# A change to a kernel

A Trainium2 kernel in raw Bass. Each change is traced through the code before it is run; then its result is given, and at the end why.

## The inputs

From the reference program:

~~~python
D_MODEL = 1024
BATCH = 1
SEQ = 512
DEPTH = 2
HEAD_DIM = 64
N_HEADS = D_MODEL // HEAD_DIM
N_KV_HEADS = 4
GRID_W = 64
NA_ROWS_MAX = 8
NA_COLS = 16
WINDOW = 128
BLOCK = 128
N_BUCKETS = 32
MAX_EXACT = 8
MAX_DISTANCE = 128
D_FF = 4 * D_MODEL
N_MIXERS = 2
N_A_LAYERS = (DEPTH + 1) // 2
N_B_LAYERS = DEPTH // 2
EPS = 1e-6
kernel_name = "hybrid_natten_swa_sqrelu_encoder"
_drawn_inputs = setup_inputs
def setup_inputs(seed: int = 0) -> dict:
    key = jax.random.key(seed)
    ks = jax.random.split(key, 14)
    f32 = jnp.float32
    D = D_MODEL
    kvd = N_KV_HEADS * HEAD_DIM
    res_scale = (2 * DEPTH) ** -0.5
    return {
        "x": jax.random.normal(ks[0], (BATCH, SEQ, D), f32),
        "mix_norm": 1.0 + 0.01 * jax.random.normal(ks[1], (DEPTH, D), f32),
        "mlp_norm": 1.0 + 0.01 * jax.random.normal(ks[2], (DEPTH, D), f32),
        "final_norm": 1.0 + 0.01 * jax.random.normal(ks[3], (D,), f32),
        "na_w_qkv": jax.random.normal(ks[4], (N_A_LAYERS, D, 3 * D), f32) * D ** -0.5,
        "na_rpb": 0.1 * jax.random.normal(ks[5], (N_A_LAYERS, N_HEADS, 2 * NA_ROWS_MAX - 1, 2 * NA_COLS - 1), f32),
        "na_w_o": jax.random.normal(ks[6], (N_A_LAYERS, D, D), f32) * D ** -0.5 * res_scale,
        "swa_w_qkv": jax.random.normal(ks[7], (N_B_LAYERS, D, D + 2 * kvd), f32) * D ** -0.5,
        "swa_sinks": 0.5 * jax.random.normal(ks[8], (N_B_LAYERS, N_HEADS), f32),
        "swa_w_o": jax.random.normal(ks[9], (N_B_LAYERS, D, D), f32) * D ** -0.5 * res_scale,
        "t5_rel_table": 0.1 * jax.random.normal(ks[10], (N_BUCKETS, N_HEADS), f32),
        "mlp_w_in": jax.random.normal(ks[11], (DEPTH, D, D_FF), f32) * D ** -0.5,
        "mlp_w_out": jax.random.normal(ks[12], (DEPTH, D_FF, D), f32) * D_FF ** -0.5 * res_scale,
    }
def setup_inputs(seed=0):
    import zlib
    import numpy as np
    out = dict(_drawn_inputs(seed))
    spreads = {}
    factors = {'mix_norm': 8.0,
     'mlp_norm': 6.749,
     'final_norm': 36.432,
     'na_rpb': 7.66,
     'swa_sinks': 8.0,
     't5_rel_table': 33.43}
    for name, (base, spread) in spreads.items():
        noise = np.random.default_rng([zlib.crc32(name.encode()), seed]).standard_normal(out[name].shape)
        drawn = base * np.exp(spread * noise) if base else spread * noise
        out[name] = __import__('jax').numpy.asarray(drawn.astype(out[name].dtype))
    for name, factor in factors.items():
        out[name] = (out[name] * factor).astype(out[name].dtype)
    return out
~~~

## The kernel

This version passes the check below. Parts that the changes do not touch are left out, as marked.

~~~python
import numpy as np
from contextlib import ExitStack
import concourse.bass as bass
from concourse import mybir
F32 = mybir.dt.float32
F32R = mybir.dt.float32r
ALU = mybir.AluOpType
ACT = mybir.ActivationFunctionType
P = 128
D, SEQ, FF = 1024, 512, 4096
HD, HEADS, KV = 64, 16, 4
ROWS, COLS = 8, 64
NA_COLS = 16
KT = D // P
PAIRS = HEADS // 2
QT = SEQ // P
BLOCKS = 8
CHUNK = BLOCKS * P
HALF = FF // 2 // P
EPS = 1e-6
LOWEST = -3.0e38
QC = COLS // QT
# ... lines 23 to 26 left out
RPB_R, RPB_C = 2 * ROWS - 1, 2 * NA_COLS - 1
PITCH = 64
BIAS_RUN = (ROWS - 1) * PITCH + BIASC
SW_FIRST = [0, 4, 1, 2, 3, 5]
SW_BLOCKS = [(0, 2), (0, 3), (1, 3), (2, 2)]
# ... lines 32 to 34 left out
UNIT = 6 * P
CH_NA, CH_NAO, CH_MLP0 = 0, 24, 32
CH_SW, CH_SWO, CH_MLP1 = 96, 108, 116
CHUNKS = 180
GR_NA, GR_NAO, GR_MLP0, GR_SW, GR_SWO, GR_MLP1 = 0, 24, 32, 80, 92, 100
# ... lines 40 to 45 left out
NA_EARLY = [(0, 8), (8, 14), (14, 20)]
SPLIT_AFTER = {0: 5, 2: 6, 4: 7, 6: 8, 7: 9}
UNITS_NA = 2 * PAIRS
TI_NA, TI_MLP0, TI_SW, TI_MLP1 = 0, 16, 48, 58
NORMS = 5
class At:
    def __init__(self, a, b=0, i=None):
        self.a, self.b, self.i = a, b, i
    def __add__(self, n):
        return At(self.a + n, self.b, self.i)
    def __mul__(self, n):
        return At(self.a * n, self.b * n, self.i)
    @property
    def v(self):
        return self.a if self.i is None or self.b == 0 else self.i * self.b + self.a
    @property
    def half(self):
        return At(self.a // 2, self.b // 2, self.i)
    @property
    def odd(self):
# ... lines 66 to 71 stand in the diff
            return ctx.enter_context(nc.sbuf_tensor(name, shape, dt))
        def sem(name):
            return ctx.enter_context(nc.semaphore(name))
        x = sb("x_res", [P, KT, SEQ])
# ... lines 76 to 78 left out
        u_hi, u_lo = sb("u_hi", [P, HALF, SEQ], F32R), sb("u_lo", [P, HALF, SEQ], F32R)
        k_hi, k_lo = sb("k_hi", [P, 2, SEQ], F32R), sb("k_lo", [P, 2, SEQ], F32R)
        v_parts = sb("v_parts", [P, 8, 2, 2, HD], F32R)
        v_quarters = v_parts[:].rearrange("p n h t d -> p n (h t) d")
        v_hi, v_lo = v_quarters[:, :, 0:4:3, :], v_quarters[:, :, 1:3, :]
        o_raw, o_tok = sb("o_raw", [P, 2, 2, HD]), sb("o_tok", [P, 2, 2, HD])
        pt_parts = sb("pt_parts", [P, 2, 8, P], F32R)
        pt_hi, pt_lo = pt_parts[:, 0, :, :], pt_parts[:, 1, :, :]
        bias = sb("bias_pairs", [P, 2, 2, ROWS * PITCH])
        probs = sb("probs", [P, 2 * UNIT])
        vT = sb("vT", [P, SEQ])
# ... lines 90 to 97 left out
        ident, ones = sb("ident", [P, P]), sb("ones", [P, P])
# ... lines 99 to 103 left out
        nmax, rsum = sb("nmax", [P, 2, QT]), sb("rsum", [P, 2, QT])
        esink, rden = sb("esink", [P, 2, QT]), sb("rden", [P, 2, 2, 2, 1])
# ... lines 106 to 108 left out
        acc = [ctx.enter_context(nc.psum_tensor(f"acc{n}", [P, SEQ], F32)) for n in range(2)]
        s_ps = ctx.enter_context(nc.psum_tensor("s_ps", [P, 2, 512], F32))
        pt_ps = ctx.enter_context(nc.psum_tensor("pt_ps", [P, 8, P], F32))
        om_ps = ctx.enter_context(nc.psum_tensor("om_ps", [P, 2, QT, P], F32))
        o_ps, misc_ps = om_ps[:, 0, :, :], om_ps[:, 1, :, :]
# ... lines 114 to 117 left out
        na_bias_landed = [sem("na_bias_landed0"), sem("na_bias_landed1")]
        t5_bias_landed = [sem("t5_bias_landed0"), sem("t5_bias_landed1")]
        y_stored, sinks_placed, rpb_reversed = sem("y_stored"), sem("sinks_placed"), sem("rpb_reversed")
        filled, pool_filled, ident_made = sem("filled"), sem("pool_filled"), sem("ident_made")
        t5_product, t5_cleared, t5_made = sem("t5_product"), sem("t5_cleared"), sem("t5_made")
        nsink_made = sem("nsink_made")
        w_hi_made, w_split, w_used = sem("w_hi_made"), sem("w_split"), sem("w_used")
        acc_taken = sem("acc_taken")
        early_done = sem("early_done")
        squared, tile_hi, tile_split = sem("squared"), sem("tile_hi"), sem("tile_split")
        x_prepared, h_split, sq_cleared = sem("x_prepared"), sem("h_split"), sem("sq_cleared")
        keys_doubled = sem("keys_doubled")
        idle_made, h_low, first_hi = sem("idle_made"), sem("h_low"), sem("first_hi")
        first_rstd_done, first_rstd_made = sem("first_rstd_done"), sem("first_rstd_made")
        stat_done, std_made, rstd_made = sem("stat_done"), sem("std_made"), sem("rstd_made")
# ... lines 133 to 139 stand in the diff
        first_logits, first_queries_hi = sem("first_logits"), sem("first_queries_hi")
        o_hi_made, o_split = sem("o_hi_made"), sem("o_split")
        y_made = sem("y_made")
        last_rstd_done = sem("last_rstd_done")
        half_tokens = [slice(0, SEQ // 2), slice(SEQ // 2, SEQ)]
# ... lines 145 to 149 left out
        def f32(ap):
            return ap.bitcast(F32)
# ... lines 152 to 161 left out
        def flat(t):
            return t.rearrange("p a b -> p (a b)")
        def rpb_rows(heads, r):
            first = rpb_dram[heads, 1 + PITCH * r:]
# ... lines 166 to 171 left out
        TOP, BOTTOM = slice(0, HD), slice(HD, P)
        na_probs = probs[:, 0:QT * ROWS * WC].rearrange("p (j n) -> p j n", j=QT)
        HEAD_ROWS = (TOP, BOTTOM)
# ... lines 175 to 180 left out
        def sw_probs(n, hh):
            blocks = SW_BLOCKS[n][1]
            at = (n % 2) * UNIT + blocks * P * hh
            return probs[:, at:at + blocks * P]
        def first_square(k):
            return probs[:, SEQ * (k % 3):SEQ * (k % 3 + 1)]
        def half_tiles(t, g):
# ... lines 188 to 193 stand in the diff
            return misc_ps if g else o_ps
        def sw_unit(p, n):
            return p * 4 + (UNITS_NA + n)
        block = ctx.enter_context(nc.Block())
        @block.sync
        def _(sp):
            def load_weights(c, place=None):
# ... lines 201 to 206 stand in the diff
            sp.dma_start(rpb_in[:], rpb).then_inc(rpb_landed, 16)
            load_weights(At(1))
            for k in range(2, KT):
                sp.dma_start(x[:, k, :], xT[k]).then_inc(x_landed[k], 16)
            load_weights(At(2))
            load_weights(At(3))
            with sp.Fori(2, CH_SW // 2) as i:
                for n in range(2):
# ... lines 215 to 221 stand in the diff
                sp.wait_ge(y_made, k + 1)
                sp.dma_start(out[k][:, half_tokens[0]], x[:, k, half_tokens[0]]).then_inc(y_stored, 16)
            for k in range(0, KT, 2):
                sp.wait_ge(y_made, KT + k + 2)
                sp.dma_start(out[k:k + 2, :, half_tokens[1]].rearrange("k p t -> p k t"),
                             x[:, k:k + 2, half_tokens[1]]).then_inc(y_stored, 16)
            sp.wait_ge(y_stored, 16 * (KT + KT // 2))
        @block.gpsimd
        def _(pool):
            nc.gpsimd.memset(rpb_pad[:], 0.0).then_inc(pool_filled, 1)
            nc.gpsimd.memset(ident[:], 0.0).then_inc(pool_filled, 1)
# ... lines 233 to 237 left out
            first = PITCH - NA_COLS - RPB_C
# ... lines 239 to 248 left out
            def masked_bias(pair, g):
# ... lines 250 to 253 left out
                for i in range(4):
                    rows, j = bias_rows(pair.odd, i // 2), 2 * g + i % 2
# ... lines 256 to 259 left out
            def split_weights(c):
                pool.wait_ge(w_hi_made, c + 1)
                pool.wait_ge(w_split, c)
                nc.gpsimd.tensor_tensor(w_lo[:, c % 2, :], w_raw[:, c % 2, :], f32(w_hi[:, c % 2, :]),
                                        ALU.subtract).then_inc(w_split, 1)
            def load_t5_bias(pair):
                heads = bass.ds((pair * 2).v, 2)
                for a in range(P // QC):
                    at = P - QC - QC * a
# ... lines 269 to 317 left out
        def _(pe):
# ... lines 319 to 326 left out
            def part(c, g, tile, ks, k0=0, first=True, last=True, taken=False, bank=None, weights=None):
                hi, lo = weights or (w_hi[:, c.odd, :], w_lo[:, c.odd, :])
                bank = acc[g.odd][:] if bank is None else bank
# ... lines 330 to 340 left out
            def early_part(ch, gr, heads_before, start, stop):
                heads = 0
                for n in range(start, stop):
                    (g, k), c, b = EARLY_BLOCKS[n], n // BLOCKS, slice(n % BLOCKS * P, (n % BLOCKS + 1) * P)
                    if n % BLOCKS == 0:
                        pe.wait_ge(w_split, ch + c + 1)
                    if k == 0 and g < 2:
                        pe.wait_ge(acc_taken, gr + g - 1)
                    if k == 0 and g == 2:
                        pe.wait_ge(logits_made, UNITS_NA + (4 * PAIRS if heads_before else 0))
                    if 2 * (k + 1) > heads:
                        heads = 2 * (k + 1)
                        pe.wait_ge(o_split, heads_before + heads)
                    bank = acc[g][:] if g < 2 else s_ps[:, g - 2, :]
                    odd = (ch + c) % 2
                    ins = product(bank, (w_hi[:, odd, b], w_lo[:, odd, b]), u_tile(k), k == 0, k == KT - 1)
                    if n % BLOCKS == BLOCKS - 1:
                        ins.then_inc(w_used, 1)
                    elif k == KT - 1:
                        ins.then_inc(early_done, 1)
# ... lines 361 to 397 left out
            def head_products(dst, queries, keys):
                parts = (((u_hi, k_hi), True, False), ((u_hi, k_lo), False, False), ((u_lo, k_hi), False, True))
# ... lines 400 to 414 left out
            def na_transpose(p, g):
                unit = p * 2 + g
                pe.wait_ge(probs_made, (unit + 1).v)
                if unit.a >= 1:
                    pe.wait_ge(pt_split, unit.v)
                for j in range(QT):
                    for b in range(2):
# ... lines 422 to 445 stand in the diff
                unit = p * 2 + g
                pe.wait_ge(pt_split, (unit + 1).v)
                pe.wait_ge(v_split, (p * 2 + 2).v)
# ... lines 449 to 456 left out
                ins.then_inc(pv_done, 1)
# ... lines 458 to 466 left out
            def na_step(m, dense=True):
                p, c, g = m + -1, m * 3 + CH_NA, m * 3 + GR_NA
                def dense_part(n, first=0, last=KT):
                    if dense:
                        part(c + n, g + n, h_tile, ALL[first:last])
                    else:
                        start, stop = NA_EARLY[n]
                        early_part(CH_NAO, GR_NAO, 0, start + first, min(start + last, stop))
# ... lines 475 to 481 left out
                na_scores(p, 1)
                dense_part(1)
                na_values(p, 0)
# ... lines 485 to 495 stand in the diff
                                     stop=True).then_inc(t5_product, 1)
                early_part(ch, gr, heads_before, LAST_OUT, len(EARLY_BLOCKS))
                for n in range(2):
                    pe.wait_ge(acc_taken, gr + n + 1)
                    part(At(ch + EARLY + n), At(gr + EARLY + n), u_tile, ALL, taken=True)
                for n in range(2, 4):
                    part(At(ch + EARLY + n), At(gr + EARLY + n), u_tile, ALL)
            def last_group(split):
                pe.wait_ge(tile_split, split + HALF)
                for n, t in enumerate(half_tokens):
                    pe.wait_ge(acc_taken, LAST_G + n - 1)
                    bank = acc[1 - n][:, t]
                    for c in range(2):
                        if n == 0:
                            pe.wait_ge(w_split, CHUNKS - 1 + c)
# ... lines 511 to 565 left out
            def sw_scores(p, n):
                if n == 0:
                    first = p.a == 0 and p.b == 0
                    pe.wait_ge(tile_split, TI_SW + 2 if first else (p + (TI_SW + 3)).v)
                    pe.wait_ge(keys_doubled, 2 if first else 4)
                pe.wait_ge(logits_made, sw_unit(p, n).v)
                kb, nb = SW_BLOCKS[n]
                for hh in range(2):
                    queries, keys = q_stack(p.odd, hh)[:, P * n:P * (n + 1)], slice(P * kb, P * (kb + nb))
                    nc.tensor.matmul(s_ps[:, hh, 0:nb * P], queries, k_stack_hi(p.odd, hh)[:, keys], start=True, stop=False)
                    ins = nc.tensor.matmul(s_ps[:, hh, 0:nb * P], queries, k_stack_lo(p.odd, hh)[:, keys], start=False,
                                           stop=True)
                ins.then_inc(scores_done, 1)
            def sw_transpose(p, n):
# ... lines 580 to 600 stand in the diff
                    pe.wait_ge(v_split, UNITS_NA + 1)
                transpose_v([vT[:, b * P:(b + 1) * P] for b in range(QT)])
            def sw_step(m, before=True, last=None):
                p, c, g = m + -1, m + (CH_SW + 4), m + (GR_SW + 4)
                def dense_part(n):
                    if last == 8:
                        early_part(CH_SWO, GR_SWO, HEADS, n + 4, n + 5)
                    elif n < 4:
                        part(c, g, h_tile, [4 + n])
                    elif last == 7:
                        early_part(CH_SWO, GR_SWO, HEADS, n - 4, n - 3)
                    else:
                        part(c + 1, g + 1, h_tile, [n - 4])
# ... lines 614 to 629 stand in the diff
            pe.wait_ge(ident_made, 1)
            first_groups()
            na_step(At(1))
            with pe.Fori(0, 3) as i:
# ... lines 634 to 640 stand in the diff
            part(At(CH_SW + 2), At(GR_SW + 2), h_tile, ALL)
            part(At(CH_SW + 3), At(GR_SW + 3), h_tile, range(4))
            sw_v_blocks(0)
            part(At(CH_SW + 3), At(GR_SW + 3), h_tile, range(4, 8))
            part(At(CH_SW + 4), At(GR_SW + 4), h_tile, ALL)
# ... lines 646 to 649 left out
            pe.wait_ge(v_split, UNITS_NA + 2)
            sw_step(At(1), before=False)
            with pe.Fori(0, 2) as i:
                for n in range(2):
                    sw_step(At(2 + n, 2, i))
            sw_step(At(6))
# ... lines 656 to 666 stand in the diff
            def split_weights(c):
                if c.a >= 2:
                    act.wait_ge(w_used, (c + -1).v)
                act.wait_ge(w_landed[c.odd], ((c.half + 1) * 16).v)
                nc.scalar.copy(w_hi[:, c.odd, :], w_raw[:, c.odd, :]).then_inc(w_hi_made, 1)
# ... lines 672 to 681 left out
            def gain_of(n, k):
                at = k + KT * n
# ... lines 684 to 704 left out
            def tile_high(g, e, dst, square=None, order=None):
# ... lines 706 to 710 left out
                if order is not None:
                    dst, src = order[0](dst), order[1](src)
                nc.scalar.copy(dst, src).then_inc(tile_hi, 1)
            def queries_high(m):
                first = m.a == 0 and m.b == 0
                act.wait_ge(acc_taken, GR_SW + 2 if first else (m + (GR_SW + 5)).v)
                src = scaled[:, 1 if first else m.odd, :]
                nc.scalar.copy(q_stack(m.odd, 0)[TOP, :], src[TOP, :]).then_inc(first_queries_hi, 1)
                nc.scalar.copy(q_stack(m.odd, 1)[BOTTOM, :], src[BOTTOM, :]).then_inc(tile_hi, 1)
# ... lines 720 to 726 left out
            def v_high(batch, dst):
                act.wait_ge(vt_done, (batch + 1).v)
                nc.scalar.copy(dst, misc_ps[:].rearrange("p n (h d) -> p n h d", h=2)).then_inc(v_hi_made, 1)
# ... lines 730 to 732 left out
            def pt_high(unit, blocks):
                act.wait_ge(pt_done, (unit + 1).v)
                nc.scalar.copy(pt_hi[:, 0:blocks, :], pt_ps[:, 0:blocks, :]).then_inc(pt_hi_made, 1)
# ... lines 736 to 787 left out
            def output_projection(ch, gr, norm):
                split_weights(At(ch + EARLY))
                for k in range(KT):
                    prepare_x(norm, At(k), lambda: act.wait_ge(acc_taken, gr + k + 1))
                    if k in SPLIT_AFTER:
                        split_weights(At(ch + SPLIT_AFTER[k]))
                load_sqrt()
# ... lines 795 to 841 left out
            def sw_exp(p, n, hh):
# ... lines 843 to 845 left out
                else:
                    act.wait_ge(logits_made, (sw_unit(p, n) + 1).v)
# ... lines 848 to 850 left out
            def sw_sinks(p, g):
                if g == 0:
                    act.wait_ge(sinks_placed, (p + 1).v)
                for hh in range(2):
                    s = slice(2 * hh, 2 * hh + 2)
# ... lines 856 to 882 stand in the diff
            split_weights(At(0))
            act.wait_ge(gain_landed, 16)
            for k in range(KT):
# ... lines 886 to 902 left out
            deviation(2)
            split_weights(At(CH_SW + 2))
            keys_high(0)
# ... lines 906 to 916 stand in the diff
                    sw_step(At(2 + n, 2, i))
            sw_step(At(8), dense=False)
            sw_pt_high(At(7), 3)
            sw_o_high(At(7), 0)
# ... lines 921 to 925 left out
        def _(dve):
            def split_weights(c):
                dve.wait_ge(w_hi_made, (c + 1).v)
                nc.vector.tensor_tensor(w_lo[:, c.odd, :], w_raw[:, c.odd, :], f32(w_hi[:, c.odd, :]),
                                        ALU.subtract).then_inc(w_split, 1)
            def clear_squares(n):
                nc.vector.memset(sqsum[:], 0.0).then_inc(sq_cleared, 1)
            def finish_x(n, k):
# ... lines 934 to 942 left out
                nc.vector.tensor_tensor(sqsum[:], sqsum[:], probs[:, SEQ * k.odd:SEQ * (k.odd + 1)],
                                        ALU.add).then_inc(h_split, 1)
            def reciprocal_deviation(n):
                dve.wait_ge(std_made, n + 1)
                nc.vector.reciprocal(rstd[:], rstd[:]).then_inc(rstd_made, 1)
                dve.wait_ge(rstd_made, n + 1)
            def scale(c, g, dst, factor, op=ALU.mult, order=lambda t: t, bank=None):
                bank = acc[g.odd][:] if bank is None else bank
                dve.wait_ge(w_used, (c + 1).v)
                nc.vector.scalar_tensor_tensor(out=dst, in0=order(bank), scalar=factor,
                                               in1=order(rstd[:]), op0=op, op1=ALU.mult).then_inc(acc_taken, 1)
            def scale_tile(c, g, e, factor, op=ALU.mult):
                if e.a >= 2:
                    dve.wait_ge(tile_split, (e + -1).v)
                scale(c, g, scaled[:, e.odd, :], factor, op)
            def tile_low(e, dst, hi, order=(lambda t: t, lambda t: t)):
# ... lines 959 to 982 stand in the diff
                nc.vector.reciprocal(dens_of(rden, g), rsum[:, g, :]).then_inc(den_made, 1)
            def na_o_sum(p, g):
                unit = p * 2 + g
                dve.wait_ge(pv_done, (unit + 1).v)
                dve.wait_ge(o_shifted, (unit + 1).v)
                if unit.a >= 1:
                    dve.wait_ge(o_split, unit.v)
                nc.vector.tensor_tensor(o_t[TOP, :, :], om_ps[TOP, :, 0, :], o_far[TOP, :, :], ALU.add)
                nc.vector.tensor_tensor(o_t[BOTTOM, :, :], om_ps[BOTTOM, :, 3, :], o_far[BOTTOM, :, :],
                                        ALU.add).then_inc(o_added, 1)
                dve.wait_ge(o_added, (unit + 1).v)
                nc.vector.tensor_tensor(o_t[TOP, :, :], om_ps[TOP, :, 1, :], o_t[TOP, :, :], ALU.add)
                nc.vector.tensor_tensor(o_t[BOTTOM, :, :], om_ps[BOTTOM, :, 2, :], o_t[BOTTOM, :, :],
                                        ALU.add).then_inc(o_summed, 1)
# ... lines 997 to 1028 left out
            def first_tiles():
# ... lines 1030 to 1032 left out
                nc.vector.reciprocal(first_std[:], first_std[:]).then_inc(rstd_made, 1)
# ... lines 1034 to 1040 left out
            def na_step(m, dense=True, before=True):
                p, c, g = m + -1, m * 3 + CH_NA, m * 3 + GR_NA
                na_logits(p, 0)
                if not before:
                    split_weights(c + 1)
                else:
                    na_o_sum(p + -1, 1)
# ... lines 1048 to 1060 stand in the diff
                    tile_low(e, u_lo[:, 8 + m.odd, :], u_hi[:, 8 + m.odd, :], (in_tiles, by_tile))
                    e = m * 2 + (TI_NA + 1)
                    scale_tile(c + 1, g + 1, e, 1.0)
                    split_weights(c + 3)
# ... lines 1065 to 1076 left out
            def add_early(ch, done_before, k):
# ... lines 1078 to 1081 left out
                bank = acc[k][:] if k < 2 else s_ps[:, k - 2, :]
                nc.vector.tensor_tensor(x[:, k, :], bank, x[:, k, :], ALU.add).then_inc(acc_taken, 1)
            def output_projection(ch, gr, norm):
                def add(k):
                    if k < EARLY:
                        add_early(ch, 0 if norm == 1 else EARLY - 1, k)
                    else:
                        add_to_x(At(ch + k), At(gr + k), At(k))
                split_weights(At(ch + EARLY))
                add(0)
                for k in range(KT):
                    if k < EARLY - 1:
                        add(k + 1)
                    elif k >= EARLY:
                        add(k)
                    finish_x(norm, At(k))
                    if k in SPLIT_AFTER:
                        split_weights(At(ch + SPLIT_AFTER[k]))
            def last_norm():
                def add(n):
# ... lines 1102 to 1105 left out
                def reciprocal(n):
                    dve.wait_ge(std_made, NORMS + n)
                    nc.vector.reciprocal(last_std[:, n, :], last_std[:, n, :]).then_inc(rstd_made, 1)
                    dve.wait_ge(last_rstd_done, n + 1)
# ... lines 1110 to 1164 left out
            def sw_logits(p, n):
                unit = sw_unit(p, n)
                dve.wait_ge(scores_done, (unit + 1).v)
                if n == 0:
                    dve.wait_ge(t5_bias_landed[p.odd], ((p.half + 1) * (16 * P // QC)).v)
                    dve.wait_ge(sinks_placed, (p + 1).v)
                dve.wait_ge(pt_done, (unit + -1).v)
                dve.sem_inc(logits_begun, 1)
                kb, nb = SW_BLOCKS[n]
                at = (kb - n + 1) * P
                for hh in range(2):
                    ins = logits(sw_probs(n, hh), s_ps[:, hh, 0:nb * P], bias[:, p.odd, hh, at:at + nb * P], sw_nsink[:, p.odd, hh:hh + 1],
                                 n // 2, 2 * hh + n % 2)
# ... lines 1178 to 1199 stand in the diff
                scale_tile(m + (CH_SW + 4), m + (GR_SW + 4), m + (TI_SW + 2), HD ** -0.5)
            def queries_low(m):
                first = m.a == 0 and m.b == 0
                src = scaled[:, 1 if first else m.odd, :]
                for hh in range(2):
                    if hh == 0:
                        dve.wait_ge(first_queries_hi, (m + 1).v)
                    else:
                        dve.wait_ge(tile_hi, TI_SW + 2 if first else (m + (TI_SW + 3)).v)
                    own, other = HEAD_ROWS[hh], HEAD_ROWS[1 - hh]
                    ins = nc.vector.tensor_tensor(q_stack(m.odd, hh)[other, :], src[own, :],
                                                  f32(q_stack(m.odd, hh)[own, :]), ALU.subtract)
                ins.then_inc(tile_split, 1)
            def keys_low(kv):
                dve.wait_ge(tile_hi, TI_SW + 2 * kv + 1)
                for hh in range(2):
                    own = HEAD_ROWS[hh]
                    ins = nc.vector.tensor_tensor(k_stack_lo(kv, hh)[own, :], scaled[own, 0, :],
                                                  f32(k_stack_hi(kv, hh)[own, :]), ALU.subtract)
                ins.then_inc(tile_split, 1)
# ... lines 1220 to 1243 stand in the diff
            nc.vector.memset(eps[:], EPS).then_inc(filled, 1)
            dve.wait_ge(filled, 1)
            nc.vector.tensor_copy(idle_a[:], ones[:]).then_inc(idle_made, 1)
            nc.vector.tensor_copy(idle_b[:].rearrange("p (a b) -> p a b", a=QT),
                                  ones[:, None, :].to_broadcast([P, QT, P])).then_inc(idle_made, 1)
# ... lines 1249 to 1274 left out
            nc.vector.tensor_copy(t5_row[:, P - 1:P - 1 + RELS], flat(misc_ps[:])[0:HEADS, 0:RELS]).then_inc(t5_made, 1)
# ... lines 1276 to 1282 left out
            scale_first_queries()
            split_weights(At(CH_SW + 3))
            queries_low(At(0))
# ... lines 1286 to 1308 stand in the diff
            mlp(CH_MLP1, GR_MLP1, TI_MLP1, 3)
def blocks_of(w):
    k, m = w.shape
    t = w.reshape(k // P, P, m // P, P).transpose(2, 0, 1, 3).reshape(-1, BLOCKS, P, P)
# ... lines 1313 to 1339 left out
def kernel(x, mix_norm, mlp_norm, final_norm, na_w_qkv, na_rpb, na_w_o, swa_w_qkv, swa_sinks, swa_w_o,
# ... lines 1341 to 1348 left out
    sw_k, sw_v = sw[:, D:D + KV * HD], sw[:, D + KV * HD:]
    sw_kv = np.concatenate([sw_k[:, :P], sw_v[:, :P], sw_k[:, P:], sw_v[:, P:]], axis=1)
    sw_o = arr(swa_w_o)[0].reshape(HEADS, HD, D)[heads].reshape(D, D)
# ... lines 1352 to 1380 left out
~~~

## The check

Each version is built for the chip and then run in the instruction-level simulator with its race detector on. The run must end, and the outputs must be finite and agree with the reference within bounds. A version can fail by a data race, a semaphore race, a deadlock, NaN or inf, wrong values, a read of memory that it has not written, or a refusal by the build. The simulator fills memory that was never written with NaN and refuses most reads of bytes that still belong to an earlier tile. The race detector takes semaphore waits and drains, with what follows from them, as order. Queue order serves between TensorE's matmuls and transposes, except in the row-tile case below; on another engine it does not order a compute instruction's write after an earlier compute instruction's read, whatever the distance. It also counts as data races, when nothing orders them, two engines on one PSUM bank and 32-partition quadrant, reads included; two matmuls from different row tiles of one tiling mode into one bank and quadrant; and two Pool instructions in which different Q7 cores both read or both write the same 16 partitions, the cores being counted from each operand's start partition. A wait on an engine's compute instruction covers its earlier compute instructions. Most reads of SBUF or PSUM bytes last written under another tensor's name are refused, padding included.

## Change 1, to the kernel above

~~~diff
--- before.py
+++ after.py
@@ -66,6 +66,7 @@
         return self.a % 2
 def encoder(nc, xT, wstream, gains, rpb, sinks, rel_table, na_mask, onehot, out):
     t5_dram = nc.dram_tensor("t5_shifted", (QC, HEADS, T5_W), F32, kind="Internal").ap()
+    rden_dram = nc.dram_tensor("inverse_sums", (2, QT, P), F32, kind="Internal").ap()
     rpb_dram = nc.dram_tensor("rpb_reversed", (HEADS, RPB_R * PITCH), F32, kind="Internal").ap()
     with ExitStack() as ctx:
         def sb(name, shape, dt=F32):
@@ -133,7 +134,8 @@
         bias_made, logits_begun = sem("bias_made"), sem("logits_begun")
         scores_done, logits_made, probs_made = sem("scores_done"), sem("logits_made"), sem("probs_made")
         pt_done, pt_hi_made, pt_split, pv_done = sem("pt_done"), sem("pt_hi_made"), sem("pt_split"), sem("pv_done")
-        o_added, o_summed, ot_done, esink_made = sem("o_added"), sem("o_summed"), sem("ot_done"), sem("esink_made")
+        o_added, o_summed, esink_made = sem("o_added"), sem("o_summed"), sem("esink_made")
+        rden_stored, rden_landed = sem("rden_stored"), sem("rden_landed")
         vt_done, v_hi_made, v_split = sem("vt_done"), sem("v_hi_made"), sem("v_split")
         den_made, exp_made, na_first_logits = sem("den_made"), sem("exp_made"), sem("na_first_logits")
         o_shifted = sem("o_shifted")
@@ -188,6 +190,17 @@
             return by_tile(t)[:, 2 * g:2 * g + 2, :, :]
         def half_blocks(t, hh):
             return t[:, 256 * hh:256 * (hh + 1)]
+        sw_v = v_parts[:].rearrange("p n h t d -> p n (h t d)").rearrange("p n (t h d) -> p n t h d", t=2, h=2)
+        sw_v_hi, sw_v_lo = sw_v[:, :, 0, :, :], sw_v[:, :, 1, :, :]
+        sw_pt = u_lo[:, 10:16, :].rearrange("p a b -> p (a b)").rearrange("p (t b h u q) -> p t b h u q", t=2, b=3, h=2, u=2)
+        sw_rden = vT[:].rearrange("p (g n) -> p g n", g=2)
+        sw_o = o_tok[:].rearrange("p h j d -> p (h j d)")
+        def dens_of(t, g):
+            return t[:, g, :, :, :].rearrange("p a b c -> p (a b c)")
+        def sw_pt_part(t, n):
+            first, blocks = SW_BLOCKS[n]
+            first -= n // 2
+            return sw_pt[:, t, first:first + blocks, :, n % 2, :].rearrange("p b h q -> p (b h) q")
         def sw_unit_by(p, n, by):
             return p + (n + by) // 4, (n + by) % 4
         def sw_bank(g):
@@ -201,6 +214,20 @@
                 if c.a >= 2 or c.b:
                     sp.wait_ge(w_split, (c + -1).v)
                 sp.dma_start(w_raw[:, c.odd, :], wstream[c.v if place is None else place]).then_inc(w_landed[c.odd], 16)
+            def turn_inverse(p, g):
+                sp.wait_ge(den_made, (p * 4 + (HEADS + 2 * g + 2)).v)
+                if p.a >= 1 or p.b:
+                    sp.wait_ge(o_summed, (p * 2 + (HEADS - 1 + g)).v)
+                sp.dma_start(rden_dram[g].rearrange("t q -> q t"), dens_of(rden, g), allow_slow_non_contiguous=True).then_inc(rden_stored, 16)
+                sp.wait_ge(rden_stored, (p * 32 + 16 * (g + 1)).v)
+                for hh in range(2):
+                    sp.dma_start(sw_rden[HEAD_ROWS[hh], g, :], rden_dram[g, 2 * hh:2 * hh + 2, :].rearrange("t q -> (t q)").partition_broadcast(HD)
+                                 ).then_inc(rden_landed, 16)
+            def sw_step(m, before=True):
+                if before:
+                    turn_inverse(m + -2, 1)
+                load_weights(m + (CH_SW + 7))
+                turn_inverse(m + -1, 0)
             load_weights(At(0))
             for k in range(2):
                 sp.dma_start(x[:, k, :], xT[k]).then_inc(x_landed[k], 16)
@@ -215,7 +242,15 @@
                     load_weights(At(n, 2, i))
             for n, place in enumerate(SW_FIRST):
                 load_weights(At(CH_SW + n), CH_SW + place)
-            with sp.Fori((CH_SW + len(SW_FIRST)) // 2, CHUNKS // 2) as i:
+            for n in range(6, 8):
+                load_weights(At(CH_SW + n))
+            sw_step(At(1), before=False)
+            with sp.Fori(0, 3) as i:
+                for n in range(2):
+                    sw_step(At(2 + n, 2, i))
+            sw_step(At(8))
+            turn_inverse(At(7), 1)
+            with sp.Fori((CH_SWO + 4) // 2, CHUNKS // 2) as i:
                 for n in range(2):
                     load_weights(At(n, 2, i))
             for k in range(KT):
@@ -422,24 +457,6 @@
                         ins = nc.tensor.transpose(pt_ps[:, 2 * j + b, :], na_probs[:, j, b * P:(b + 1) * P],
                                                   ident[:])
                 ins.then_inc(pt_done, 1)
-            def values(dst, tiles, v_blocks, hh):
-                last = len(tiles) - 1
-                for b, (t, n) in enumerate(zip(tiles, v_blocks)):
-                    def low():
-                        nc.tensor.matmul(dst[:, HD * hh:HD * (hh + 1)], pt_lo[:, t, :], v_hi[:, n, hh, :], start=False,
-                                         stop=False)
-                    if b:
-                        low()
-                    ins = nc.tensor.matmul(dst, pt_hi[:, t, :], v_parts[:, n, hh, :, :].rearrange("p a b -> p (a b)"),
-                                           start=b == 0, stop=b == last)
-                    if not b:
-                        low()
-                return ins
-            def transpose_o(done, bank):
-                pe.wait_ge(o_summed, (done + 1).v)
-                for jj in range(2):
-                    ins = nc.tensor.transpose(bank[:, jj, :], o_tok[:, jj, :, :].rearrange("p a b -> p (a b)"), ident[:])
-                ins.then_inc(ot_done, 1)
             def outputs_read(units):
                 pe.wait_ge(o_summed, units.v)
             def na_values(p, g):
@@ -485,11 +502,9 @@
                 na_transpose(p, 1)
                 dense_part(2)
                 na_values(p, 1)
-            def output_projection(ch, gr, heads_before, start, bank):
+            def output_projection(ch, gr, heads_before, start, with_table):
                 early_part(ch, gr, heads_before, start, LAST_OUT)
-                if bank is not None:
-                    transpose_o(At(heads_before + HEADS - 1), bank)
-                else:
+                if with_table:
                     pe.wait_ge(table_landed, 16 * 2)
                     outputs_read(At(UNITS_NA))
                     nc.tensor.matmul(flat(misc_ps[:])[0:HEADS, 0:RELS], table[:], onehot_sb[:], start=True,
@@ -580,21 +595,25 @@
                 unit = sw_unit(p, n)
                 pe.wait_ge(probs_made, (unit + 1).v)
                 pe.wait_ge(pt_split, unit.v)
-                at = 0
-                for hh in range(2):
-                    for b in range(SW_BLOCKS[n][1]):
-                        ins = nc.tensor.transpose(pt_ps[:, at, :], sw_probs(n, hh)[:, b * P:(b + 1) * P], ident[:])
-                        at += 1
+                for b in range(SW_BLOCKS[n][1]):
+                    for hh in range(2):
+                        ins = nc.tensor.transpose(pt_ps[:, 2 * b + hh, :], sw_probs(n, hh)[:, b * P:(b + 1) * P], ident[:])
                 ins.then_inc(pt_done, 1)
-            def sw_values(p, n):
-                kb, nb = SW_BLOCKS[n]
-                pe.wait_ge(pt_split, (sw_unit(p, n) + 1).v)
-                if n % 2 == 0:
-                    pe.wait_ge(o_split, (p * 2 + (HEADS - 1 + n // 2)).v)
-                for hh in range(2):
-                    ins = values(sw_bank(n // 2)[:, 2 * hh + n % 2, :], range(nb * hh, nb * hh + nb),
-                                 range(4 * p.odd + kb, 4 * p.odd + kb + nb), hh)
-                ins.then_inc(pv_done, 1)
+            def sw_values(p, g):
+                pe.wait_ge(pt_split, (sw_unit(p, 2 * g + 1) + 1).v)
+                pe.wait_ge(o_summed, (p * 2 + (HEADS - 1 + g)).v)
+                dst = flat(sw_bank(g)).rearrange("p (h u q) -> p h u q", h=2, u=2)
+                def products(b, units, start=False, stop=False):
+                    block = 4 * p.odd + g + b
+                    stationary = [t[:, block, :, :].rearrange("p h d -> p (h d)") for t in (sw_v_hi, sw_v_lo)]
+                    for n, (v, t) in enumerate(((0, 0), (0, 1), (1, 0))):
+                        ins = nc.tensor.matmul(dst[:, :, units, :], stationary[v], sw_pt[:, t, b, :, units, :],
+                                               start=start and n == 0, stop=stop and n == 2)
+                    return ins
+                both, only = ((0, 1), 2) if g == 0 else ((1, 2), 0)
+                products(both[0], slice(0, 2), start=True)
+                products(only, slice(1 - g, 2 - g))
+                products(both[1], slice(0, 2), stop=True).then_inc(pv_done, 2)
             def sw_v_blocks(kv):
                 pe.wait_ge(acc_taken, GR_SW + 2 * kv + 3)
                 if kv:
@@ -614,16 +633,14 @@
                 for n in range(4):
                     if before or n >= 1:
                         sw_transpose(*sw_unit_by(p, n, -1))
-                    if n == 0 and before:
-                        transpose_o(p * 2 + (HEADS - 2), sw_bank(0))
-                    if n == 2 and before:
-                        transpose_o(p * 2 + (HEADS - 1), sw_bank(1))
                     dense_part(2 * n)
-                    dense_part(2 * n + 1)
                     if n < 3 or last != 8:
                         sw_scores(*sw_unit_by(p, n, 1))
-                    if before or n >= 1:
-                        sw_values(*sw_unit_by(p, n, -1))
+                    dense_part(2 * n + 1)
+                    if n == 0 and before:
+                        sw_values(p + -1, 1)
+                    if n == 2:
+                        sw_values(p, 0)
             pe.wait_ge(idle_made, 2)
             keep_busy(12)
             pe.wait_ge(filled, 1)
@@ -634,7 +651,7 @@
                 for n in range(2):
                     na_step(At(2 + n, 2, i))
             na_step(At(8), dense=False)
-            output_projection(CH_NAO, GR_NAO, 0, NA_EARLY[-1][1], None)
+            output_projection(CH_NAO, GR_NAO, 0, NA_EARLY[-1][1], True)
             mlp(CH_MLP0, GR_MLP0, TI_MLP0, 1)
             part_after_norm(At(CH_SW), At(GR_SW), 2)
             part(At(CH_SW + 1), At(GR_SW + 1), h_tile, ALL)
@@ -656,11 +673,9 @@
             sw_step(At(7), last=7)
             sw_step(At(8), last=8)
             sw_transpose(At(7), 3)
-            early_part(CH_SWO, GR_SWO, HEADS, 12, 14)
-            transpose_o(At(2 * HEADS - 2), sw_bank(0))
-            early_part(CH_SWO, GR_SWO, HEADS, 14, 16)
-            sw_values(At(7), 3)
-            output_projection(CH_SWO, GR_SWO, HEADS, 2 * BLOCKS, sw_bank(1))
+            early_part(CH_SWO, GR_SWO, HEADS, 12, 16)
+            sw_values(At(7), 1)
+            output_projection(CH_SWO, GR_SWO, HEADS, 2 * BLOCKS, False)
             mlp(CH_MLP1, GR_MLP1, TI_MLP1, 3)
         @block.scalar
         def _(act):
@@ -856,27 +871,29 @@
                     ins = nc.scalar.activation(esink[:, g, s], nmax[:, g, s], ACT.Exp, bias=sw_sink[:, p.odd, hh:hh + 1])
                 ins.then_inc(esink_made, 1)
             def sw_pt_high(p, n):
-                pt_high(sw_unit(p, n), 2 * SW_BLOCKS[n][1])
+                act.wait_ge(pt_done, (sw_unit(p, n) + 1).v)
+                nc.scalar.copy(sw_pt_part(0, n), pt_ps[:, 0:2 * SW_BLOCKS[n][1], :]).then_inc(pt_hi_made, 1)
             def sw_o_high(p, g):
-                act.wait_ge(ot_done, (p * 2 + (g + 1)).v)
-                nc.scalar.copy(half_blocks(u_hi[:, p.v, :], g), flat(sw_bank(g)[:, 0:2, :])).then_inc(o_hi_made, 1)
+                act.wait_ge(o_summed, (p * 2 + (HEADS + g + 1)).v)
+                nc.scalar.copy(half_blocks(u_hi[:, p.v, :], g), sw_o).then_inc(o_hi_made, 1)
             def sw_step(m, before=True, dense=True):
                 p = m + -1
                 for n in range(4):
                     if before or n >= 1:
                         sw_pt_high(*sw_unit_by(p, n, -1))
+                    if n == 0 and before:
+                        sw_o_high(p + -1, 0)
+                    if n == 2 and dense:
+                        queries_high(m)
                     sw_exp(p, n, 0)
                     sw_exp(p, n, 1)
-                    if n % 2 == 1:
-                        sw_sinks(p, n // 2)
-                    if n == 0 and before:
-                        sw_o_high(p + -1, 0)
+                    if n == 1:
+                        sw_sinks(p, 0)
                     if n == 2 and before:
                         sw_o_high(p + -1, 1)
-                    if n == 2 and dense:
-                        queries_high(m)
                     if n == 3:
                         split_weights(m + (CH_SW + 6))
+                        sw_sinks(p, 1)
             act.dma_start(gain[:], gains).then_inc(gain_landed, 16)
             act.wait_ge(filled, 2)
             load_sqrt()
@@ -906,11 +923,11 @@
             split_weights(At(CH_SW + 3))
             queries_high(At(0))
             split_weights(At(CH_SW + 4))
-            v_high(At(UNITS_NA), v_hi[:, 0:4, :, :])
+            v_high(At(UNITS_NA), sw_v_hi[:, 0:4, :, :])
             split_weights(At(CH_SW + 5))
             keys_high(1)
             split_weights(At(CH_SW + 6))
-            v_high(At(UNITS_NA + 1), v_hi[:, 4:8, :, :])
+            v_high(At(UNITS_NA + 1), sw_v_hi[:, 4:8, :, :])
             sw_step(At(1), before=False)
             with act.Fori(0, 3) as i:
                 for n in range(2):
@@ -959,24 +976,14 @@
                 dve.wait_ge(tile_hi, (e + 1).v)
                 nc.vector.tensor_tensor(order[0](dst), order[1](scaled[:, e.odd, :]), order[0](f32(hi)),
                                         ALU.subtract).then_inc(tile_split, 1)
-            def v_low(batch, s):
+            def v_low(batch, hi, lo):
                 dve.wait_ge(v_hi_made, (batch + 1).v)
-                nc.vector.tensor_tensor(v_lo[:, s, :, :], misc_ps[:].rearrange("p n (h d) -> p n h d", h=2),
-                                        f32(v_hi[:, s, :, :]), ALU.subtract).then_inc(v_split, 1)
+                nc.vector.tensor_tensor(lo, misc_ps[:].rearrange("p n (h d) -> p n h d", h=2), f32(hi),
+                                        ALU.subtract).then_inc(v_split, 1)
             def pt_low(unit, blocks):
                 dve.wait_ge(pt_hi_made, (unit + 1).v)
                 nc.vector.tensor_tensor(pt_lo[:, 0:blocks, :], pt_ps[:, 0:blocks, :], f32(pt_hi[:, 0:blocks, :]),
                                         ALU.subtract).then_inc(pt_split, 1)
-            def o_sum(done, unit, g, bank, dens):
-                dve.wait_ge(pv_done, (unit + 1).v)
-                parts = bank[:].rearrange("p i (t d) -> p i d t", t=2)
-                dens(g)
-                nc.vector.tensor_reduce(o_raw[:].rearrange("p h j d -> p (h j) d"), parts, mybir.AxisListType.X, ALU.add).then_inc(o_added, 1)
-                dve.wait_ge(o_added, (done + 1).v)
-                nc.vector.tensor_tensor(o_tok[:].rearrange("p j h d -> p h j d"), o_raw[:],
-                                        rden[:, g, :, :, :].to_broadcast([P, 2, 2, HD]), ALU.mult).then_inc(o_summed, 1)
-            def dens_of(t, g):
-                return t[:, g, :, :, :].rearrange("p a b c -> p (a b c)")
             def na_inverse(p, g):
                 unit = p * 2 + g
                 dve.wait_ge(exp_made, (unit + 1).v)
@@ -1048,13 +1055,13 @@
                 na_inverse(p, 0)
                 if before:
                     na_o_low(p + -1, 1)
-                v_low(p * 2, slice(0, 4))
+                v_low(p * 2, v_hi[:, 0:4, :, :], v_lo[:, 0:4, :, :])
                 if dense:
                     e = m * 2 + TI_NA
                     scale_tile(c, g, e, HD ** -0.5)
                 na_logits(p, 1)
                 pt_low(p * 2, 8)
-                v_low(p * 2 + 1, slice(4, 8))
+                v_low(p * 2 + 1, v_hi[:, 4:8, :, :], v_lo[:, 4:8, :, :])
                 na_inverse(p, 1)
                 if dense:
                     split_weights(c + 2)
@@ -1178,22 +1185,28 @@
                     if hh == 0:
                         ins.then_inc(first_logits, 1)
                 ins.then_inc(logits_made, 1)
-            def sw_o_sum(p, g):
-                done = p * 2 + (HEADS + g)
-                def dens(g):
-                    dve.wait_ge(esink_made, (p * 2 + (g + 1)).v)
-                    nc.vector.tensor_tensor(dens_of(rden, g), rsum[:, g, :], esink[:, g, :], ALU.add).then_inc(den_made, 1)
-                    made = p * 4 + (HEADS + 2 * g)
-                    dve.wait_ge(den_made, (made + 1).v)
-                    nc.vector.reciprocal(dens_of(rden, g), dens_of(rden, g)).then_inc(den_made, 1)
-                    dve.wait_ge(den_made, (made + 2).v)
-                o_sum(done, sw_unit(p, 2 * g + 1), g, sw_bank(g), dens)
+            def sw_inverse(p, g):
+                made = p * 4 + (HEADS + 2 * g)
+                dve.wait_ge(esink_made, (p * 2 + (g + 1)).v)
+                nc.vector.tensor_tensor(dens_of(rden, g), rsum[:, g, :], esink[:, g, :], ALU.add).then_inc(den_made, 1)
+                dve.wait_ge(den_made, (made + 1).v)
+                nc.vector.reciprocal(dens_of(rden, g), dens_of(rden, g)).then_inc(den_made, 1)
             def sw_pt_low(p, n):
-                pt_low(sw_unit(p, n), 2 * SW_BLOCKS[n][1])
+                dve.wait_ge(pt_hi_made, (sw_unit(p, n) + 1).v)
+                nc.vector.tensor_tensor(sw_pt_part(1, n), pt_ps[:, 0:2 * SW_BLOCKS[n][1], :], f32(sw_pt_part(0, n)),
+                                        ALU.subtract).then_inc(pt_split, 1)
+            def sw_normalise(p, g):
+                dve.wait_ge(pv_done, (sw_unit(p, 2 * g + 1) + 1).v)
+                dve.wait_ge(rden_landed, (p * 64 + 32 * (g + 1)).v)
+                bank = flat(sw_bank(g)).rearrange("p (h n) -> p h n", h=2)
+                for hh in range(2):
+                    rows = HEAD_ROWS[hh]
+                    ins = nc.vector.tensor_tensor(sw_o[rows, :], bank[rows, hh, :], sw_rden[rows, g, :], ALU.mult)
+                ins.then_inc(o_summed, 1)
             def sw_o_low(p, g):
                 dve.wait_ge(o_hi_made, (p * 2 + (HEADS + g + 1)).v)
-                nc.vector.tensor_tensor(half_blocks(u_lo[:, p.v, :], g), flat(sw_bank(g)[:, 0:2, :]),
-                                        half_blocks(f32(u_hi[:, p.v, :]), g), ALU.subtract).then_inc(o_split, 1)
+                nc.vector.tensor_tensor(half_blocks(u_lo[:, p.v, :], g), sw_o, half_blocks(f32(u_hi[:, p.v, :]), g),
+                                        ALU.subtract).then_inc(o_split, 1)
             def scale_first_queries():
                 scale_tile(At(CH_SW + 1), At(GR_SW + 1), At(TI_SW + 1), HD ** -0.5)
             def scale_queries(m):
@@ -1220,24 +1233,28 @@
             def sw_step(m, before=True, dense=True):
                 p = m + -1
                 for n in range(4):
+                    if n == 0 and before:
+                        sw_normalise(p + -1, 0)
                     if before or n >= 1:
                         sw_pt_low(*sw_unit_by(p, n, -1))
+                    if n < 3 or dense:
+                        sw_logits(*sw_unit_by(p, n, 1))
+                    if n == 0 and before:
+                        sw_inverse(p + -1, 1)
                     if n == 0:
                         split_weights(m + (CH_SW + 5))
-                    if n == 1 and before:
-                        sw_o_sum(p + -1, 1)
-                    if n == 3:
-                        sw_o_sum(p, 0)
-                    if n < 3 or dense:
-                        sw_logits(*sw_unit_by(p, n, 1))
                     if n == 0 and before:
                         sw_o_low(p + -1, 0)
                     if n == 1 and dense:
                         scale_queries(m)
+                    if n == 1:
+                        sw_inverse(p, 0)
+                    if n == 2 and before:
+                        sw_normalise(p + -1, 1)
+                    if n == 2 and dense:
+                        queries_low(m)
                     if n == 2 and before:
                         sw_o_low(p + -1, 1)
-                    if n == 2 and dense:
-                        queries_low(m)
                     if n == 3 and not dense:
                         split_weights(m + (CH_SW + 6))
             nc.vector.memset(ones[:], 1.0).then_inc(filled, 1)
@@ -1286,23 +1303,25 @@
             dve.wait_ge(t5_stored, 16 * QC)
             scale(At(CH_SW + 2), At(GR_SW + 2), vT[:, :], 1.0)
             split_weights(At(CH_SW + 4))
-            v_low(At(UNITS_NA), slice(0, 4))
+            v_low(At(UNITS_NA), sw_v_hi[:, 0:4, :, :], sw_v_lo[:, 0:4, :, :])
             scale_tile(At(CH_SW + 3), At(GR_SW + 3), At(TI_SW + 2), 1.0)
             split_weights(At(CH_SW + 5))
             keys_low(1)
             dve.wait_ge(vt_done, UNITS_NA + 1)
             scale(At(CH_SW + 4), At(GR_SW + 4), vT[:, :], 1.0)
             sw_logits(At(0), 0)
-            v_low(At(UNITS_NA + 1), slice(4, 8))
+            v_low(At(UNITS_NA + 1), sw_v_hi[:, 4:8, :, :], sw_v_lo[:, 4:8, :, :])
             sw_step(At(1), before=False)
             with dve.Fori(0, 3) as i:
                 for n in range(2):
                     sw_step(At(2 + n, 2, i))
             sw_step(At(8), dense=False)
             sw_pt_low(At(7), 3)
+            sw_inverse(At(7), 1)
+            sw_normalise(At(7), 0)
+            split_weights(At(CH_SWO + 3))
             sw_o_low(At(7), 0)
-            split_weights(At(CH_SWO + 3))
-            sw_o_sum(At(7), 1)
+            sw_normalise(At(7), 1)
             clear_squares(3)
             sw_o_low(At(7), 1)
             output_projection(CH_SWO, GR_SWO, 3)
~~~

### Trace

1. Hunks in order.
- DRAM `rden_dram` [2,4,128] is added. `ot_done` goes; `rden_stored` and `rden_landed` come.
- Views: `sw_v` on `v_parts`, `sw_pt` on `u_lo[:,10:16]`, `sw_rden` on `vT`, `sw_o` on `o_tok`.
- SP: `turn_inverse`, a stepped weight schedule, and a shifted final loop.
- PE: `values` and `transpose_o` removed; transposes reordered; `sw_values` per half with V stationary and `pv_done` by 2; step and tail order changed.
- ACT: `sw_pt_high`, `sw_o_high` and step order changed.
- DVE: `sw_inverse`, `sw_normalise` and `sw_o_low` from `sw_o`; step and tail order changed.

2. View sizes. `sw_pt` needs 2·3·2·2·128 = 3072 elements, and six tiles of 512 give 3072. `sw_o` is 2·2·64 = 256 wide, the same as `half_blocks`. `sw_rden` is 2 by 256 in a 512-wide `vT`. In `sw_pt_part`, the b step is 512 and the h step 256, so (b h) merges. Whether another user holds `u_lo` tiles 10 to 15 depends on omitted lines near `q_stack` and `k_stack`; no verdict rests on it.

3. Do the products cover the right blocks? For g=0, units 0 and 1 have blocks 0–1 and 0–2: both (0,1), and block 2 for unit 1 only. For g=1, subtracting one gives blocks 0–2 and 1–2: both (1,2), and block 0 for unit 2 only. V block `4*p.odd+g+b` agrees. The first matmul has `start=True` over all 512 columns, so every later one accumulates on set bits. Rows (h d) against columns (h u q) leave the diagonal that `bank[rows, hh, :]` takes. Arithmetic is consistent.

4. Could `sw_pt` be overwritten early? `sw_values(p,0)` is issued at n=2; the transpose of unit (p,2) comes at n=3. ACT waits for that `pt_done`, which covers the earlier matmuls. For g=1, values are issued at n=0 and unit (p+1,0) is transposed at n=1. This closes.

5. Counts. `pv_done` after half (p,g) is 16+4p+2g+2, which equals `sw_unit(p,2g+1)+1`. `o_summed` after `sw_normalise(p,g)` is 17+2p+g. The wait in `sw_values` asks for 2p+15+g, the same half of the preceding pair. Good.

6. Weights. SP loads 102 and 103, then m+103 for m=1..8, i.e. 104..111; the last loop starts at 2·56 = 112. At m=2, load 105 waits `w_split` 104, made by DVE step 2 after `sw_inverse(0,1)`, and ACT wants 105 only at step 3. At the end, load 112 waits for 111, made by DVE's split of chunk 110 at n=3 of step 8. No cycle appears.

7. `vT` reuse. The first `sw_rden` write needs `sw_inverse(0,0)`, after DVE's `v_low(At(UNITS_NA + 1), ...)`, which waited on `v_hi_made` and, behind it, the V transposes. Closed. `rden[:,g]` is rewritten for the next pair only after `sw_normalise(p,g)` waited on `rden_landed`; SP waited on `rden_stored` before those loads. Closed as a buffer matter, if the landed wait itself is sound.

8. Is it sound? Every turn puts two DMAs on one `rden_landed`, 32 in all. `sw_normalise(p,g)` waits `p*64+32*(g+1)`. For (0,0) the target is 32; for (0,1) 64; for (1,0) 96. Does something hold the next turn's increments until the earlier wait has been met?
- Turn (0,1) after wait 32: DVE step 2, n=0, runs `sw_normalise(0,0)` first and then `sw_inverse(0,1)`, whose `den_made` SP awaits. Held.
- Turn (1,0) after wait 64: DVE step 2 runs `sw_inverse(1,0)` at n=1, while `sw_normalise(0,1)` runs at n=2. SP waits `den_made` 22 and `o_summed` 1·2+15 = 17, which is `sw_normalise(0,0)`. It then waits `rden_stored` 48, which counts stores only. None of these needs turn (0,1)'s loads to have landed.

So turn (1,0)'s loads may be in flight with turn (0,1)'s while DVE awaits 64. The Trainium skill's DMA page says completion is not FIFO per issuing engine, and that two in-flight DMAs sharing one semaphore can let a wait pass before the earlier has landed. The kernel's `w_landed[c.odd]` uses two semaphores for overlapping loads; `rden_landed` has just one.

9. Middle trip, p=3: `sw_normalise(3,1)` waits 256, while turn (4,0) is released by `sw_inverse(4,0)` at n=1 and `o_summed` 23, made by `sw_normalise(3,0)`. Same overlap. Tail: `sw_inverse(7,1)` precedes `sw_normalise(7,0)`, and turn (7,1) waits `o_summed` 30, which is `sw_normalise(6,1)`; the wait for 480 can meet either turn's increments.

10. `o_tok` write after read on DVE. From `sw_o_low(p,0)` (n=0) to `sw_normalise(p,1)` (n=2): `sw_pt_low` at n=1 raises `pt_split`, PE transposes after it, ACT copies, and DVE waits `pt_hi_made` at n=2. Ordered. From `sw_o_low(0,1)` (step 2, n=2) to `sw_normalise(1,0)` (step 3, n=0): the latter's `pv_done` needs `pt_split` from n=2 ahead of the read, and its `rden_landed` needs `den_made` from n=1. The n=3 waits on `pt_hi_made` and `scores_done` lead back to `sw_pt_low(1,1)`, `queries_low` and logits (1,3), all before that read. The `logits` helper is omitted, so a wait in it cannot be excluded; on printed lines this is a second, later fault, a data race.

11. Cross-engine reads of `o_tok`: ACT's `sw_o_high` is followed by DVE's wait on `o_hi_made` in `sw_o_low`, before the next normalise. Closed. GpSimd touches none of the new PSUM operands, and `sw_normalise` has one PSUM input.

12. Ranking. The overlap on `rden_landed` is reached first, at the wait for 64 in step 2, and exists by ordering on every schedule. The `o_tok` reuse follows in step 3. The forecast is a semaphore race: the wait for turn (0,1) can be met partly by increments from turn (1,0).

Verdict before the run: it fails with a semaphore race (chance of passing: 10 in 100).

### Result

The version failed with a data race.

~~~text
RaceCondition: Single-core race (core 0)
WRITE(o_tok) without proper synchronization with prior op READ(o_tok) which is DVE instruction #617, but this WRITE is only synchronized with DVE instructions through #616.
Prior Instruction I-5925 : DVE TensorTensor out=[dt.float32r@u_lo_set:R[DVE_tmp_5932][[8192, 128], [1, 256]]] in=[dt.float32@o_tok_set:[[256, 128], [1, 256]], dt.float32@u_hi_set:R[DVE_tmp_5930][[8192, 128], [1, 256]]] op=AluOpType.subtract  update:S[o_split]++1
Current Instruction I-5951 : DVE TensorTensor wait:S[rden_landed]>=R[DVE_tmp_5948] out=[dt.float32@o_tok_set:[[256, 64], [1, 256]]] in=[dt.float32@om_ps_set:[[1024, 64], [1, 256]], dt.float32@vT_set:[[512, 64], [1, 256]]] op=AluOpType.mult 
~~~

## Trying a fix

Step 10 found this reuse of `o_tok`: READ #617, I-5925, is `sw_o_low` raising `o_split`; WRITE I-5951 is the next half's `sw_normalise`, ordered only through #616. Its own write needs a wait on `o_split`. The shared `rden_landed` of steps 8 and 9 also needs one semaphore per half.

~~~diff
--- before.py
+++ after.py
@@ -136,5 +136,6 @@
         pt_done, pt_hi_made, pt_split, pv_done = sem("pt_done"), sem("pt_hi_made"), sem("pt_split"), sem("pv_done")
         o_added, o_summed, esink_made = sem("o_added"), sem("o_summed"), sem("esink_made")
-        rden_stored, rden_landed = sem("rden_stored"), sem("rden_landed")
+        rden_stored = sem("rden_stored")
+        rden_landed = [sem("rden_landed0"), sem("rden_landed1")]
         vt_done, v_hi_made, v_split = sem("vt_done"), sem("v_hi_made"), sem("v_split")
         den_made, exp_made, na_first_logits = sem("den_made"), sem("exp_made"), sem("na_first_logits")
@@ -223,5 +224,5 @@
                 for hh in range(2):
                     sp.dma_start(sw_rden[HEAD_ROWS[hh], g, :], rden_dram[g, 2 * hh:2 * hh + 2, :].rearrange("t q -> (t q)").partition_broadcast(HD)
-                                 ).then_inc(rden_landed, 16)
+                                 ).then_inc(rden_landed[g], 16)
             def sw_step(m, before=True):
                 if before:
@@ -1198,5 +1199,6 @@
             def sw_normalise(p, g):
                 dve.wait_ge(pv_done, (sw_unit(p, 2 * g + 1) + 1).v)
-                dve.wait_ge(rden_landed, (p * 64 + 32 * (g + 1)).v)
+                dve.wait_ge(rden_landed[g], ((p + 1) * 32).v)
+                dve.wait_ge(o_split, (p * 2 + (HEADS + g)).v)
                 bank = flat(sw_bank(g)).rearrange("p (h n) -> p h n", h=2)
                 for hh in range(2):
~~~

Before half (p,g), `o_split` reaches 16+2p+g exactly with the previous half's `sw_o_low`, already issued on DVE, so the wait closes the reuse without a deadlock. Each half now gets 32 increments per pair, and its next turn waits for the `o_summed` raised after its landed wait. Both counts close. What remains is a fault hidden behind the first stop, such as the use of `u_lo` tiles 10 to 15 in left-out lines. Chance of passing: 77 in 100.

The patched version passed the check.

The run confirms the patched version under the check; it was not run on a chip. The `o_split` wait cures the reuse and gives up none of the change. The cause says "also needs one semaphore per half", which is false: the wait for `rden_stored` 48 already puts turn (1,0)'s loads after turn (0,1)'s. Separate counts are harmless, but the run tested both changes together.

## Why change 1 failed

The check decides the case: on DVE, queue order does not order a write after an earlier read. The first such pair in the loop is `sw_o_low(0,1)` at n=2 of step 2 and `sw_normalise(1,0)` opening step 3, and the reported order through #616 fits it: `queries_low`, just ahead of the read, is what the scores awaited at n=3 lead back to. Its waits lead back to instructions before that read, none to the read itself.

Before the change, `sw_o_low` read the PSUM bank. `o_tok` was read by the PE transposes, and `ot_done`, then `o_hi_made`, carried those reads back to DVE before the next `o_sum`. The change made `sw_o_low` itself a reader of `o_tok`, and no wait between this read and the next write reached it.

On a chip only the checker appears to object. The Trainium skill makes VectorE strict FIFO and says one intervening op removed even the measured stale read-after-write. Several ops stand here. It measures no write after read.

The trace in hindsight. Step 10 had the pair and the missing order, but ranked it second and hedged on the omitted `logits`. Its "Ordered" for `sw_o_low(p,0)` to `sw_normalise(p,1)` is false at p=7: in the tail `sw_normalise(At(7), 1)` follows `sw_o_low(At(7), 0)` with no `sw_pt_low` between. The patched version's wait, for `o_split` 31 there, orders that pair too.

Step 8 is wrong where it says none of SP's waits needs the loads of turn (0,1) to have landed. The wait for `rden_stored` 48 is on a store issued after those loads. The Trainium skill says a semaphore increment lands after every earlier write of that SDMA engine, across its queues. By its rule for k, the load's slowest dimension of 64 partitions and the store's 128 both give 16 engines, so the full count covers the loads. An increment ordered after those that a wait counted is safe. The cited warning was applied without following the store.

Step 9 repeats the error for the middle and the tail, and step 12 called the overlap certain. The tries kept it in the cause. The `o_split` wait is what supplies the missing order on `o_tok`; the split of `rden_landed` supplies none there.

To carry over. When a buffer gains a reader on DVE and is rewritten by DVE, find before each rewrite a wait or drain that covers the last read: one that reaches the read or a later compute instruction, not only the instruction before it. Before calling a shared DMA semaphore racy, check what an intervening wait on a later DMA covers.
